# A change to a kernel

A Trainium2 kernel in Tile for eight cores. Each change is traced through the code before it is run; then its result is given, and at the end why.

## The inputs

From the reference program:

~~~python
D_MODEL = 1024
BATCH = 1
SEQ = 1024
DEPTH = 2
N_A = DEPTH // 2
N_B = DEPTH - N_A
HEAD_DIM = 64
N_HEADS = D_MODEL // HEAD_DIM
N_META = 16
BLOCK = 128
PAD = BLOCK - N_META
D_DECAY_LORA = max(32, int(round(1.8 * D_MODEL ** 0.5 / 32)) * 32)
D_AAA_LORA = max(32, int(round(1.8 * D_MODEL ** 0.5 / 32)) * 32)
D_MV_LORA = max(32, int(round(1.3 * D_MODEL ** 0.5 / 32)) * 32)
D_GATE_LORA = max(32, int(round(0.6 * D_MODEL ** 0.8 / 32)) * 32)
D_FF = int(math.ceil(8 * D_MODEL / 3 / 256)) * 256
CONV_WIDTH = 3
GN_EPS = 64e-5
RMS_EPS = 1e-6
kernel_name = "yoco_rwkv7_stickbreaking_hybrid"
~~~

The reference program's inputs, by name, type and shape, before any split over the cores:

~~~text
x: bfloat16 [1, 1024, 1024]
meta_tokens: bfloat16 [16, 1024]
norm_mix_g: bfloat16 [2, 1024]
norm_ffn_g: bfloat16 [2, 1024]
ffn_up: bfloat16 [2, 1024, 5632]
ffn_conv_w: bfloat16 [2, 3, 5632]
ffn_conv_b: bfloat16 [2, 5632]
ffn_down: bfloat16 [2, 2816, 1024]
rw_mix: bfloat16 [1, 6, 1024]
rw_wr: bfloat16 [1, 1024, 1024]
rw_wk: bfloat16 [1, 1024, 1024]
rw_wv: bfloat16 [1, 1024, 1024]
rw_wo: bfloat16 [1, 1024, 1024]
rw_w0: bfloat16 [1, 1024]
rw_w1: bfloat16 [1, 1024, 64]
rw_w2: bfloat16 [1, 64, 1024]
rw_a0: bfloat16 [1, 1024]
rw_a1: bfloat16 [1, 1024, 64]
rw_a2: bfloat16 [1, 64, 1024]
rw_g1: bfloat16 [1, 1024, 160]
rw_g2: bfloat16 [1, 160, 1024]
rw_kk: bfloat16 [1, 1024]
rw_ka: bfloat16 [1, 1024]
rw_rk: bfloat16 [1, 16, 64]
rw_lnx_g: bfloat16 [1, 1024]
rw_lnx_b: bfloat16 [1, 1024]
rw_v0: bfloat16 [0, 1024]
rw_v1: bfloat16 [0, 1024, 32]
rw_v2: bfloat16 [0, 32, 1024]
kv_norm_g: bfloat16 [1024]
sb_wk: bfloat16 [1024, 1024]
sb_wv: bfloat16 [1024, 1024]
sb_wq: bfloat16 [1, 1024, 1024]
sb_wo: bfloat16 [1, 1024, 1024]
final_norm_g: bfloat16 [1024]
~~~

## The kernel

This version passes the check below.

~~~python
from contextlib import ExitStack
import numpy as np
import concourse.bass as bass
from concourse import mybir
from concourse.kernels.custom_comms.mesh import tile_mesh_alltoall_device, tile_mesh_allgather_device
AF = mybir.ActivationFunctionType
OP = mybir.AluOpType
BF = mybir.dt.bfloat16
HF = mybir.dt.float16
F32 = mybir.dt.float32
G8 = [list(range(8))]
L, D, NM, T, NC_ = 1040, 1024, 16, 130, 8
E0 = T + 4
E1 = T + 2
FF, F2 = 2816, 5632
C = 64
NCH = 17
LP = NCH * C
NPAIR = 9
LN2 = float(np.log(2.0))
GN_EPS, RMS_EPS = 64e-5, 1e-6
def input_shard_spec():
    ax = ("core_a", "core_b", "hbm")
    return {
        "rw_kk": (None, ax),
        "rw_ka": (None, ax),
        "rw_rk": (None, ax, None),
        "rw_lnx_g": (None, ax),
        "rw_lnx_b": (None, ax),
    }
def _consts():
    p = np.arange(128)[:, None]
    c = np.arange(128)[None, :]
    same = (p // 64) == (c // 64)
    ident = (p == c).astype(np.float32)
    lt = (same & (p < c)).astype(np.float32)
    le = (same & (p <= c)).astype(np.float32)
    gt = (same & (p > c)).astype(np.float32)
    bones = same.astype(np.float32)
    i64 = ((p % 64) == np.arange(64)[None, :]).astype(np.float32)
    nst = -(p > c).astype(np.float32)
    nstc = -(p <= c).astype(np.float32)
    am = (p < c).astype(np.float32)
    parts = dict(ident=ident, mask=np.concatenate([lt, le, lt, le, gt], 1), bones=bones, i64=i64, nst=nst, nstc=nstc, am=am)
    offs, cols, o = {}, [], 0
    for k, v in parts.items():
        offs[k] = (o, v.shape[1])
        cols.append(v)
        o += v.shape[1]
    return np.ascontiguousarray(np.concatenate(cols, 1).astype(np.float16)), offs
def kernel(tc, ins, outs):
    nc = tc.nc
    V, A, P, PE = nc.vector, nc.scalar, nc.gpsimd, nc.tensor
    pid = nc.partition_id()
    s1 = (pid + 7) // 8
    flip = [0]
    def evac(out, in_):
        flip[0] ^= 1
        if flip[0]:
            A.copy(out, in_)
        else:
            V.tensor_copy(out, in_)
    cnp, coff = _consts()
    cdram = nc.inline_tensor(cnp, name="consts")
    cpool = tc.sbuf_pool(name="cpool", bufs=1)
    wpool = tc.sbuf_pool(name="wpool", bufs=12)
    with cpool as cp, wpool as wp:
        def slab_rows(w2d, k0, n=4, gate=None):
            t = wp.tile([128, 4, 1024], BF, name="slab", tag="slab")
            if gate is not None:
                P.tensor_copy(t[0:1, 0, 0:1], gate)
            nc.sync.dma_start(out=t[:, 0:n, :], in_=w2d[k0 * 128:(k0 + n) * 128, :].rearrange("(k p) n -> p k n", p=128))
            return t
        def slab_cols(w2d, c0):
            t = wp.tile([128, 8, 512], BF, name="slabc", tag="slab")
            nc.sync.dma_start(out=t[:], in_=w2d[:, c0:c0 + 512].rearrange("(k p) n -> p k n", p=128))
            return t
        def two(w2d, gate=None):
            return [slab_rows(w2d, 0, gate=gate), slab_rows(w2d, 4)]
        def ksl(slabs, kt, m):
            return slabs[kt // 4][:, kt % 4, m * 128:(m + 1) * 128]
        cst = cp.tile([128, cnp.shape[1]], HF, name="cst")
        A.dma_start(out=cst[:, 0:128], in_=cdram[:, 0:128])
        A.preload_act_table_set("natural_log_exp_and_others")
        def cc(name):
            o, n = coff[name]
            return cst[:, o:o + n]
        ident = cc("ident")
        identb = cp.tile([128, 128], BF, name="identb")
        V.tensor_copy(identb[:], ident)
        ones = cp.tile([128, 128], BF, name="ones")
        V.memset(ones[:], 1.0)
        mb = cp.tile([128, E0], BF, name="mb")
        V.memset(mb[:], 1.0)
        V.memset(mb[:, 0:2], 0.0)
        epsr = cp.tile([128, 1], F32, name="epsr")
        V.memset(epsr[:], RMS_EPS)
        epsg = cp.tile([128, 1], F32, name="epsg")
        V.memset(epsg[:], GN_EPS)
        bkk = cp.tile([128, 1], F32, name="bkk")
        V.memset(bkk[:], 10.0 * LN2)
        H = cp.tile([128, 8, E0], F32, name="H")
        VT = cp.tile([128, 112], F32, name="VT")
        CV = [cp.tile([128, 4, 44], F32, name=f"CV{i}") for i in range(2)]
        YG = cp.tile([128, 4 + LP], HF, name="YG")
        V.memset(YG[:, 0:4], 0.0)
        rstack = ExitStack()
        rp = rstack.enter_context(tc.sbuf_pool(name="rcv", bufs=1))
        rcv = {}
        for nme in "wakvrg":
            rcv[nme] = rp.tile([128, LP], HF, name=f"r_{nme}")
            P.memset(rcv[nme][:, L:LP], 0.0)
        p1stack = ExitStack()
        p1 = p1stack.enter_context(tc.sbuf_pool(name="p1", bufs=1))
        AR = p1.tile([128, 2, LP], BF, name="AR")
        ARc = AR[:].rearrange("p a (c s) -> p a c s", s=C)
        PP = p1.tile([128, NCH, C + 1], F32, name="PP")
        aF = p1.tile([128, NCH, C], HF, name="aF")
        bt = p1.tile([128, NCH, C], BF, name="bt")
        kt = p1.tile([128, NCH, C], BF, name="kt")
        bh = p1.tile([128, NCH, C], HF, name="bh")
        kh = p1.tile([128, NCH, C], HF, name="kh")
        bvb = p1.tile([128, LP], HF, name="bvb")
        SS = p1.tile([128, NCH + 1, C], HF, name="SS")
        SBD = p1.tile([128, NCH, 128], HF, name="SBD")
        GT = p1.tile([128, NCH, 128], HF, name="GT")
        ch = lambda t: t[:].rearrange("p (c s) -> p c s", s=C)
        fl = lambda t: t[:].rearrange("p c s -> p (c s)")
        rv = {n: ch(rcv[n]) for n in rcv}
        pieces = [(0, 512), (512, 512), (1024, 64)]
        with tc.sbuf_pool(name="p0", bufs=1) as sp, tc.psum_pool(name="q0", bufs=8) as pp:
            def bank(dt=F32):
                return pp.tile([128, 512 if dt is F32 else 1024], dt, name="bk", tag="bk")
            xa = sp.tile([128, 1024], BF, name="xa")
            xm = sp.tile([22, 1024], BF, name="xm")
            offx = nc.s_assert_within(pid * T - 20 * s1, 0, 890, skip_runtime_bounds_check_because="core 0 starts at 0, core 7 at 890")
            xin = ins["x"][0]
            vA = sp.tile([64, 128], BF, name="vA")
            vB = sp.tile([37, 128], BF, name="vB")
            nc.sync.dma_start(out=xa[:], in_=xin[bass.ds(offx, 128), :])
            nc.sync.dma_start(out=xm[0:6, :], in_=xin[bass.ds(offx + 128, 6), :])
            nc.sync.dma_start(out=xm[6:22, :], in_=ins["meta_tokens"][:, :])
            A.dma_start(out=vA[0:16, :], in_=ins["norm_mix_g"][:].flatten().rearrange("(r p) -> r p", p=128))
            A.dma_start(out=vA[16:64, :], in_=ins["rw_mix"][:].flatten().rearrange("(r p) -> r p", p=128))
            w1t = sp.tile([128, 8, 64], BF, name="w1t")
            a1t = sp.tile([128, 8, 64], BF, name="a1t")
            g1t = sp.tile([128, 8, 160], BF, name="g1t")
            w2t = sp.tile([65, 1024], BF, name="w2t")
            a2t = sp.tile([65, 1024], BF, name="a2t")
            g2a = sp.tile([128, 1024], BF, name="g2a")
            g2b = sp.tile([32, 1024], BF, name="g2b")
            nc.sync.dma_start(out=w1t[:], in_=ins["rw_w1"][0].rearrange("(k p) n -> p k n", p=128))
            nc.sync.dma_start(out=a1t[:], in_=ins["rw_a1"][0].rearrange("(k p) n -> p k n", p=128))
            nc.sync.dma_start(out=g1t[:], in_=ins["rw_g1"][0].rearrange("(k p) n -> p k n", p=128))
            nc.sync.dma_start(out=w2t[0:64, :], in_=ins["rw_w2"][0])
            nc.sync.dma_start(out=a2t[0:64, :], in_=ins["rw_a2"][0])
            nc.sync.dma_start(out=w2t[64:65, :], in_=ins["rw_w0"][:])
            nc.sync.dma_start(out=a2t[64:65, :], in_=ins["rw_a0"][:])
            wk = two(ins["rw_wk"][0])
            nc.sync.dma_start(out=cst[:, 128:], in_=cdram[:, 128:])
            for nm, r0, n in (("rw_kk", 32, 1), ("rw_ka", 33, 1), ("rw_rk", 34, 1), ("rw_lnx_g", 35, 1), ("rw_lnx_b", 36, 1), ("norm_ffn_g", 0, 16), ("kv_norm_g", 16, 8), ("final_norm_g", 24, 8)):
                nc.sync.dma_start(out=vB[r0:r0 + n, :], in_=ins[nm][:].flatten().rearrange("(r p) -> r p", p=128))
            wr = two(ins["rw_wr"][0])
            wv = two(ins["rw_wv"][0])
            nc.sync.dma_start(out=g2a[:], in_=ins["rw_g2"][0, 0:128, :])
            nc.sync.dma_start(out=g2b[:], in_=ins["rw_g2"][0, 128:160, :])
            cvr = sp.tile([88, 2, 2, 128], BF, name="cvr")
            for l in range(2):
                nc.sync.dma_start(out=cvr[:, l, 0, :], in_=ins["ffn_conv_w"][l, 0:2, :].flatten().rearrange("(r p) -> r p", p=128))
                nc.sync.dma_start(out=cvr[0:44, l, 1, :], in_=ins["ffn_conv_w"][l, 2, :].rearrange("(r p) -> r p", p=128))
                nc.sync.dma_start(out=cvr[44:88, l, 1, :], in_=ins["ffn_conv_b"][l, :].rearrange("(r p) -> r p", p=128))
            P.memset(kh[:], 1.0)
            P.memset(kh[:, :, 0:1], 0.0)
            P.memset(SBD[:], 0.0)
            P.memset(GT[:], 0.0)
            P.memset(SS[:, 0, :], 0.0)
            P.memset(PP[:, :, 0:1], 1.0)
            sq = sp.tile([128, 1024], BF, name="sq")
            ss = sp.tile([128, 2], F32, name="ss")
            V.memset(ss[:], 1.0)
            A.activation(sq[:], xa[:], AF.Square, accum_out=ss[:, 0:1])
            V.scalar_tensor_tensor(sq[0:22, :], xm[:], 1.0, xm[:], OP.mult, OP.mult, accum_out=ss[0:22, 1:2])
            rs = sp.tile([128, 2], F32, name="rs")
            A.activation(rs[:], ss[:], AF.Ln, scale=1.0 / D, bias=epsr[:])
            A.activation(rs[:], rs[:], AF.Exp, scale=-0.5)
            b = bank(BF)
            PE.transpose(b[:, 0:64], vA[:], identb[0:64, 0:64])
            vt = sp.tile([128, 64], F32, name="vt")
            vtb = sp.tile([128, 64], BF, name="vtb")
            V.tensor_copy(vt[:], b[:, 0:64])
            V.tensor_copy(vtb[:], b[:, 0:64])
            V.tensor_copy(VT[:, 0:16], vt[:, 0:16])
            na = sp.tile([128, 1024], HF, name="na")
            nm_ = sp.tile([22, 1024], HF, name="nm_")
            V.tensor_scalar(na[:], xa[:], rs[:, 0:1], None, OP.mult)
            V.tensor_scalar(nm_[:], xm[:], rs[0:22, 1:2], None, OP.mult)
            def vb(i, n, k=8):
                return vtb[:, i:i + k].unsqueeze(2).to_broadcast([128, k, n])
            xpn = sp.tile([128, 8, 154], HF, name="xpn")
            V.memset(xpn[:, :, 0:4], 0.0)
            b2 = bank(HF)
            for k in range(8):
                PE.transpose(b2[:, k * 22:(k + 1) * 22], nm_[:, k * 128:(k + 1) * 128], ident[0:22, 0:22])
            for q in range(2):
                b = bank(HF)
                for k in range(4 * q, 4 * q + 4):
                    PE.transpose(b[:, (k % 4) * 128:(k % 4 + 1) * 128], na[:, k * 128:(k + 1) * 128], ident)
                if q == 0:
                    V.tensor_tensor(xpn[:, 0:4, 20:148], b[:, 0:512].rearrange("p (k t) -> p k t", k=4), vb(0, 128, 4), OP.mult)
                else:
                    for k in range(4, 8):
                        A.activation(xpn[:, k, 20:148], b[:, (k % 4) * 128:(k % 4 + 1) * 128], AF.Copy, scale=vt[:, k:k + 1])
            b2v = b2[:, 0:176].rearrange("p (k t) -> p k t", k=8)
            V.tensor_tensor(xpn[:, :, 148:154], b2v[:, :, 0:6], vb(0, 6), OP.mult)
            V.tensor_tensor(xpn[:, :, 4:20], b2v[:, :, 6:22], vb(0, 16), OP.mult)
            off = 20 * s1
            ng = sp.tile([128, 8, T], HF, name="ng")
            dx = sp.tile([128, 8, T], HF, name="dx")
            V.tensor_copy(ng[:], xpn[:, :, bass.ds(off + 4, T)])
            V.tensor_tensor(dx[:], xpn[:, :, bass.ds(off + 3, T)], ng[:], OP.subtract)
            def mix_tile():
                return sp.tile([128, 8, T], HF, name="mx", tag="mx", bufs=4)
            def mixed_v(i):
                m = mix_tile()
                for k in range(8):
                    V.scalar_tensor_tensor(m[:, k, :], dx[:, k, :], vt[:, 16 + 8 * i + k:17 + 8 * i + k], ng[:, k, :], OP.mult, OP.add)
                return m
            def mixed_a(i):
                m = mix_tile()
                for k in range(8):
                    A.activation(m[:, k, :], dx[:, k, :], AF.Copy, scale=vt[:, 16 + 8 * i + k:17 + 8 * i + k])
                V.tensor_tensor(m[:], m[:], ng[:], OP.add)
                return m
            def mixed_p(i):
                m = mix_tile()
                P.tensor_tensor(m[:], dx[:], vb(16 + 8 * i, T), OP.mult)
                P.tensor_tensor(m[:], m[:], ng[:], OP.add)
                return m
            sndt = [wp.tile([128, 4096], HF, name="slabh", tag="slab") for _ in range(2)]
            snd = {}
            for i, nme in enumerate("wakrvg"):
                o = (i % 3) * 8 * T
                snd[nme] = sndt[i // 3][:, o:o + 8 * T].rearrange("p (k t) -> p k t", k=8)
            def a2a(nme):
                tile_mesh_alltoall_device(tc, rcv[nme][:, 0:L].rearrange("p (r t) -> p r t", r=8), snd[nme], replica_groups=G8)
            xg = mixed_p(5)
            xw = mixed_v(1)
            xaa = mixed_a(4)
            b = bank()
            for k in range(8):
                PE.matmul(b[0:64, 0:T], w1t[:, k, :], xw[:, k, :], start=(k == 0), stop=(k == 7))
            b2 = bank()
            for k in range(8):
                PE.matmul(b2[0:64, 0:T], a1t[:, k, :], xaa[:, k, :], start=(k == 0), stop=(k == 7))
            tw = sp.tile([65, T], HF, name="tw")
            ta = sp.tile([65, T], HF, name="ta")
            V.memset(tw[64:65, :], 1.0)
            V.memset(ta[64:65, :], 1.0)
            A.activation(tw[0:64, :], b[0:64, 0:T], AF.Tanh)
            A.copy(ta[0:64, :], b2[0:64, 0:T])
            xk = mixed_v(2)
            for nme, w2, tt, sc in (("w", w2t, tw, -0.5 * float(np.exp(-0.5))), ("a", a2t, ta, -0.5)):
                tmp = sp.tile([128, 8, T], F32, name="tmp")
                for g in range(3):
                    m0, n = 3 * g, min(3, 8 - 3 * g)
                    b = bank()
                    for j in range(n):
                        PE.matmul(b[:, j * T:(j + 1) * T], w2[:, (m0 + j) * 128:(m0 + j + 1) * 128], tt[:], start=True, stop=True)
                    A.activation(tmp[:, m0:m0 + n, :], b[:, 0:n * T].rearrange("p (m t) -> p m t", m=n), AF.Tanh, scale=0.5)
                V.tensor_scalar(snd[nme], tmp[:], sc, sc, OP.mult, OP.add)
                a2a(nme)
            b = bank()
            for k in range(8):
                PE.matmul(b[:, 0:T], g1t[:, k, 0:128], xg[:, k, :], start=(k == 0), stop=(k == 7))
            b2 = bank()
            for k in range(8):
                PE.matmul(b2[0:32, 0:T], g1t[:, k, 128:160], xg[:, k, :], start=(k == 0), stop=(k == 7))
            tg1 = sp.tile([128, T], HF, name="tg1")
            tg2 = sp.tile([32, T], HF, name="tg2")
            A.activation(tg1[:], b[:, 0:T], AF.Tanh, scale=0.5)
            A.activation(tg2[:], b2[0:32, 0:T], AF.Tanh, scale=0.5)
            A.preload_act_table_set("natural_log_exp_and_others")
            P.tensor_scalar(tg1[:], tg1[:], 0.5, 0.5, OP.mult, OP.add)
            P.tensor_scalar(tg2[:], tg2[:], 0.5, 0.5, OP.mult, OP.add)
            xr = mixed_p(0)
            xv = mixed_v(3)
            def proj(dst, slabs, src):
                for g in range(3):
                    m0, n = 3 * g, min(3, 8 - 3 * g)
                    b = bank()
                    for j in range(n):
                        for k in range(8):
                            PE.matmul(b[:, j * T:(j + 1) * T], ksl(slabs, k, m0 + j), src[:, k, :], start=(k == 0), stop=(k == 7))
                    evac(dst[:, m0:m0 + n, :], b[:, 0:n * T].rearrange("p (m t) -> p m t", m=n))
            proj(snd["k"], wk, xk)
            a2a("k")
            xpr = sp.tile([128, 8, 154], BF, name="xpr")
            P.memset(xpr[:, :, 0:4], 0.0)
            b = bank(BF)
            for k in range(8):
                PE.transpose(b[:, k * 128:(k + 1) * 128], xa[:, k * 128:(k + 1) * 128], identb[:])
            b2 = bank(BF)
            for k in range(8):
                PE.transpose(b2[:, k * 22:(k + 1) * 22], xm[:, k * 128:(k + 1) * 128], identb[0:22, 0:22])
            A.copy(xpr[:, :, 20:148], b[:].rearrange("p (k t) -> p k t", k=8))
            b2v = b2[:, 0:176].rearrange("p (k t) -> p k t", k=8)
            A.copy(xpr[:, :, 148:154], b2v[:, :, 0:6])
            A.copy(xpr[:, :, 4:20], b2v[:, :, 6:22])
            P.tensor_copy(H[:], xpr[:, :, bass.ds(off, E0)])
            b = bank(BF)
            PE.transpose(b[:, 0:37], vB[:], identb[0:37, 0:37])
            V.tensor_copy(VT[:, 16:53], b[:, 0:37])
            kkv, kav, rkv, lgv, lbv = (VT[:, 48 + i:49 + i] for i in range(5))
            cum = wp.tile([128, 2048], F32, name="slabf", tag="slab")[:, 0:LP]
            Pinv = wp.tile([128, 2048], F32, name="slabf", tag="slab")[:, 0:LP].rearrange("p (c s) -> p c s", s=C)
            rn = wp.tile([128, 2048], F32, name="slabf", tag="slab")[:, 0:LP]
            hb = wp.tile([128, 4096], HF, name="slabh", tag="slab")
            Ph, kkn, nb = (hb[:, i * LP:(i + 1) * LP].rearrange("p (c s) -> p c s", s=C) for i in range(3))
            cumc = cum.rearrange("p (c s) -> p c s", s=C)
            V.tensor_tensor_scan(cum, fl(kh), rcv["w"][:], 0.0, OP.mult, OP.add)
            A.activation(PP[:, :, 1:C + 1], cumc, AF.Exp)
            A.activation(Pinv, cumc, AF.Exp, scale=-1.0)
            V.tensor_tensor(Ph, Pinv, PP[:, :, C:C + 1].to_broadcast([128, NCH, C]), OP.mult)
            kam = sp.tile([128, 2], F32, name="kam")
            V.tensor_scalar(kam[:, 0:1], kav, -1.0, None, OP.mult)
            V.tensor_scalar(kam[:, 1:2], kav, -1.0, 1.0, OP.mult, OP.add)
            t1 = aF
            V.tensor_scalar(fl(t1), rcv["a"][:], kam[:, 0:1], kam[:, 1:2], OP.mult, OP.add)
            proj(snd["r"], wr, xr)
            a2a("r")
            k2 = sp.tile([128, NCH, C], HF, name="k2")
            V.tensor_tensor(k2[:], rv["k"], t1[:], OP.mult)
            ksq = bt
            A.activation(fl(ksq), rcv["k"][:], AF.Square, scale=kkv)
            for o, n in pieces:
                b = bank()
                PE.matmul(b[:, 0:n], cc("bones"), fl(ksq)[:, o:o + n], start=True, stop=True)
                V.tensor_scalar(rn[:, o:o + n], b[:, 0:n], 1e-24, float(2.0 ** 20), OP.max, OP.mult)
            A.activation(rn, rn, AF.Ln)
            A.activation(rn, rn, AF.Exp, scale=-0.5, bias=bkk[:])
            P.tensor_tensor(kh[:], k2[:], Ph, OP.mult)
            V.tensor_tensor(kt[:], k2[:], Pinv, OP.mult)
            V.scalar_tensor_tensor(kkn.rearrange("p c s -> p (c s)"), rcv["k"][:], kkv, rn, OP.mult, OP.mult)
            proj(snd["v"], wv, xv)
            a2a("v")
            V.tensor_tensor(nb, kkn, rv["a"], OP.mult)
            V.tensor_tensor(ARc[:, 0], kkn, PP[:, :, 0:C], OP.mult)
            V.tensor_tensor(bt[:], nb, Pinv, OP.mult)
            V.tensor_tensor(aF[:], kkn, PP[:, :, 0:C], OP.mult)
            P.tensor_tensor(bh[:], nb, Ph, OP.mult)
            for g in range(3):
                m0, n = 3 * g, min(3, 8 - 3 * g)
                b = bank()
                for j in range(n):
                    PE.matmul(b[:, j * T:(j + 1) * T], g2a[:, (m0 + j) * 128:(m0 + j + 1) * 128], tg1[:], start=True, stop=False)
                    PE.matmul(b[:, j * T:(j + 1) * T], g2b[:, (m0 + j) * 128:(m0 + j + 1) * 128], tg2[:], start=False, stop=True)
                evac(snd["g"][:, m0:m0 + n, :], b[:, 0:n * T].rearrange("p (m t) -> p m t", m=n))
            a2a("g")
            wo0 = two(ins["rw_wo"][0], rcv["g"][0:1, 0:1])
            V.tensor_tensor(ARc[:, 1], rv["r"], PP[:, :, 1:C + 1], OP.mult)
            for l in range(2):
                b = bank(BF)
                PE.transpose(b[:, 0:88], cvr[:, l, 0, :], identb[0:88, 0:88])
                PE.transpose(b[:, 88:176], cvr[:, l, 1, :], identb[0:88, 0:88])
                A.copy(CV[l][:], b[:, 0:176].rearrange("p (a m) -> p a m", a=4))
            rk = sp.tile([128, LP], HF, name="rk")
            P.tensor_tensor(ch(rk), rv["r"], k2[:], OP.mult)
            brk = sp.tile([128, 128], HF, name="brk")
            V.tensor_scalar(brk[:], cc("bones"), rkv, None, OP.mult)
            for o, n in pieces:
                b = bank()
                PE.matmul(b[:, 0:n], brk[:], rk[:, o:o + n], start=True, stop=True)
                V.tensor_tensor(bvb[:, o:o + n], b[:, 0:n], rcv["v"][:, o:o + n], OP.mult)
            V.tensor_scalar(bvb[:], bvb[:], lbv, None, OP.add)
        with ExitStack():
            np_ = [128] * 8 + [64]
            flat = lambda t: t[:].rearrange("p c s -> p (c s)")
            btf, ktf, bhf, khf, aFf = flat(bt), flat(kt), flat(bh), flat(kh), flat(aF)
            mones = p1.tile([128, 128], HF, name="mones")
            V.tensor_scalar(mones[:], cc("bones"), 1.0 / 64, None, OP.mult)
            with tc.sbuf_pool(name="p1b", bufs=5) as st, tc.psum_pool(name="q1b", bufs=2) as pp:
                def b1(dt=F32):
                    return pp.tile([128, 512 if dt is F32 else 1024], dt, name="b1", tag="b1")
                def b2(i=None):
                    return pp.tile([128, 2, 512], F32, name="b2", tag="b2", bufs=3)
                load = {"A": 0.0, "V": 0.0}
                def ev(out, in_, cols):
                    ca, cv = load["A"] + cols * 0.83 + 190, load["V"] + cols * 1.04 + 130
                    if ca <= cv:
                        load["A"] = ca
                        A.copy(out, in_)
                    else:
                        load["V"] = cv
                        V.tensor_copy(out, in_)
                def scan_chunk(c, TM, UW):
                    par = c % 2
                    rs_ = slice(64 * par, 64 * par + 64)
                    if c < NCH - 1:
                        b = b1()
                        for h in range(2):
                            hs = slice(64 * h, 64 * h + 64)
                            PE.matmul(b[hs, 0:64], TM[rs_, 2, hs], UW[rs_, h, 0:64], start=True, stop=False, skip_group_check=True)
                            PE.matmul(b[hs, 0:64], TM[rs_, 3, hs], TM[rs_, 0, hs], start=False, stop=False, skip_group_check=True)
                        PE.matmul(b[:, 0:64], GT[:, c, :], SS[:, c, :], start=False, stop=True, skip_group_check=True)
                        V.scalar_tensor_tensor(SS[:, c + 1, :], SS[:, c, :], PP[:, c, C:C + 1], b[:, 0:64], OP.mult, OP.add)
                        load["V"] += 200
                    P.tensor_copy(SBD[0:64, c, 0:64], SS[0:64, c, :])
                    P.tensor_copy(SBD[64:128, c, 64:128], SS[64:128, c, :])
                def finish(g, y):
                    o, n = pieces[g]
                    mu = b1()
                    PE.matmul(mu[:, 0:n], mones[:], y[:, 0:n], start=True, stop=True)
                    V.tensor_tensor(y[:, 0:n], y[:, 0:n], mu[:, 0:n], OP.subtract)
                    y2 = st.tile([128, 512], BF, name="y2", bufs=1)
                    A.activation(y2[:, 0:n], y[:, 0:n], AF.Square)
                    yield
                    va = b1()
                    PE.matmul(va[:, 0:n], mones[:], y2[:, 0:n], start=True, stop=True)
                    rs2 = st.tile([128, 512], F32, name="rs2", bufs=1)
                    A.activation(rs2[:, 0:n], va[:, 0:n], AF.Ln, bias=epsg[:])
                    rs3 = st.tile([128, 512], HF, name="rs3", bufs=1)
                    A.activation(rs3[:, 0:n], rs2[:, 0:n], AF.Exp, scale=-0.5)
                    yield
                    V.scalar_tensor_tensor(y[:, 0:n], y[:, 0:n], lgv, rs3[:, 0:n], OP.mult, OP.mult)
                    P.tensor_tensor(y[:, 0:n], y[:, 0:n], bvb[:, o:o + n], OP.add)
                    P.tensor_tensor(YG[:, 4 + o:4 + o + n], y[:, 0:n], rcv["g"][:, o:o + n], OP.mult)
                ys = [None] * 3
                def pair(p):
                    n = np_[p]
                    t0 = 128 * p
                    nch = n // 64
                    idn = ident[0:n, 0:n]
                    MK = st.tile([128, 2, 512], HF, name="MK", bufs=5)
                    MA = st.tile([128, 2, 128], HF, name="MA", bufs=3)
                    b = b2()
                    bA = b1()
                    for h in range(2):
                        hs = slice(64 * h, 64 * h + 64)
                        ar = AR[hs, :, t0:t0 + n]
                        bv = b[0:n, h, :].rearrange("p (a t) -> p a t", a=4)
                        PE.matmul(bv[:, 0:2, 0:n], btf[hs, t0:t0 + n], ar, start=True, stop=True)
                        PE.matmul(bv[:, 2:4, 0:n], ktf[hs, t0:t0 + n], ar, start=True, stop=True)
                    mk4 = MK[:].rearrange("p h (a t) -> p h a t", a=4)
                    b4 = b[:].rearrange("p h (a t) -> p h a t", a=4)
                    mskv = cc("mask")[:, 0:512].rearrange("p (a t) -> p a t", a=4)
                    for h in range(2):
                        V.tensor_tensor(mk4[0:n, h, :, 0:n], b4[0:n, h, :, 0:n], mskv[0:n, :, 0:n], OP.mult)
                    bAs = [bA, b1()]
                    for h in range(2):
                        hs = slice(64 * h, 64 * h + 64)
                        PE.matmul(bAs[h][0:n, 0:n], AR[hs, 0, t0:t0 + n], btf[hs, t0:t0 + n], start=True, stop=True)
                        V.tensor_tensor(MA[0:n, h, 0:n], bAs[h][0:n, 0:n], cc("mask")[0:n, 512:512 + n], OP.mult)
                    load["V"] += 1800
                    mk = [[MK[0:n, h, o:o + n] for o in range(0, 512, 128)] + [MA[0:n, h, 0:n]] for h in range(2)]
                    yield
                    TM = st.tile([128, 4, 128], HF, name="TM", bufs=5)
                    b = b1(HF)
                    for i, src in enumerate((rcv["v"][:, t0:t0 + n], aFf[:, t0:t0 + n], bhf[:, t0:t0 + n], khf[:, t0:t0 + n])):
                        PE.transpose(b[0:n, i * 128:(i + 1) * 128], src, ident)
                    ev(TM[0:n], b[0:n, 0:512].rearrange("p (a c) -> p a c", a=4), 512)
                    full = n == 128
                    def npev(b, lo, hi):
                        t = st.tile([128, 2, 320], HF, name="NP", bufs=8)
                        if full:
                            ev(t[:, :, lo:hi], b[:, :, lo:hi], 2 * (hi - lo))
                        else:
                            for o in range(lo, 256, 128):
                                ev(t[0:n, :, o:o + n], b[0:n, :, o:o + n], 2 * n)
                            ev(t[0:n, :, 256:320], b[0:n, :, 256:320], 128)
                        return t
                    b = b2()
                    for h in range(2):
                        PE.matmul(b[0:n, h, 0:n], mk[h][0], mk[h][4], start=True, stop=True)
                        PE.matmul(b[0:n, h, 128:128 + n], mk[h][4], mk[h][0], start=True, stop=True)
                        PE.matmul(b[0:n, h, 256:320], idn, cc("i64")[0:n, :], start=True, stop=False)
                        for o in range(0, n, 64):
                            PE.matmul(b[0:n, h, 256:320], idn, mk[h][0][:, o:o + 64], start=False, stop=(o + 64 == n))
                    cur = npev(b, 0, 320)
                    yield
                    for it in range(1, 5):
                        b = b2()
                        last = it == 4
                        for h in range(2):
                            Pm, PT, TT = cur[0:n, h, 0:n], cur[0:n, h, 128:128 + n], cur[0:n, h, 256:320]
                            o = 128 if last else 0
                            PE.matmul(b[0:n, h, o:o + n], PT, Pm, start=True, stop=True)
                            if full and not last:
                                PE.matmul(b[:, h, 128:320], Pm, cur[:, h, 128:320], start=True, stop=False, skip_group_check=True)
                            else:
                                if not last:
                                    PE.matmul(b[0:n, h, 128:128 + n], Pm, PT, start=True, stop=True)
                                PE.matmul(b[0:n, h, 256:320], Pm, TT, start=True, stop=False, skip_group_check=True)
                            PE.matmul(b[0:n, h, 256:320], idn, TT, start=False, stop=True, skip_group_check=True)
                        cur = npev(b, 128 if last else 0, 320)
                        yield
                    b = b2()
                    TF = st.tile([128, 2, 128], HF, name="TF", bufs=4)
                    Xv = st.tile([128, 2, 64], HF, name="Xv", bufs=4)
                    UW = st.tile([128, 2, 128], HF, name="UW", bufs=5)
                    for h in range(2):
                        Pm, TT = cur[0:n, h, 128:128 + n], cur[0:n, h, 256:320]
                        PE.matmul(b[0:n, h, 0:64], Pm, TT, start=True, stop=False)
                        PE.matmul(b[0:n, h, 0:64], idn, TT, start=False, stop=True)
                        PE.matmul(b[0:n, h, 128:192], mk[h][2], TM[0:n, 0, 64 * h:64 * h + 64], start=True, stop=True)
                    for h in range(2):
                        V.tensor_tensor(TF[0:n, h, 0:n].rearrange("p (a t) -> p a t", t=64), b[0:n, h, 0:64].unsqueeze(1).to_broadcast([n, n // 64, 64]), cc("bones")[0:n, 0:n].rearrange("p (a t) -> p a t", t=64), OP.mult)
                    load["V"] += 500
                    ev(Xv[0:n], b[0:n, :, 128:192], 128)
                    yield
                    b = b1()
                    for h in range(2):
                        o = h * 128
                        PE.matmul(b[0:n, o:o + 64], TF[0:n, h, 0:n], Xv[0:n, h, :], start=True, stop=True)
                        PE.matmul(b[0:n, o + 64:o + 128], TF[0:n, h, 0:n], TM[0:n, 1, 64 * h:64 * h + 64], start=True, stop=True)
                    ev(UW[0:n, :, :], b[0:n, 0:256].rearrange("p (a t) -> p a t", a=2), 256)
                    yield
                    if 2 * p < NCH - 1:
                        b = b2()
                        for par in range(2):
                            rs_ = slice(64 * par, 64 * par + 64)
                            for h in range(2):
                                hs = slice(64 * h, 64 * h + 64)
                                PE.matmul(b[hs, par, 0:64], UW[rs_, h, 64:128], TM[rs_, 2, hs], start=True, stop=True)
                        for h in range(2):
                            hs = slice(64 * h, 64 * h + 64)
                            ev(GT[hs, 2 * p:2 * p + 2, hs], b[hs, :, 0:64], 128)
                    bq = b1()
                    for h in range(2):
                        hs = slice(64 * h, 64 * h + 64)
                        PE.matmul(bq[hs, 0:n], UW[0:n, h, 64:128], mk[h][1], start=True, stop=True)
                    Qt = st.tile([128, 128], HF, name="Qt", bufs=5)
                    V.tensor_tensor(Qt[:, 0:n], bq[:, 0:n], AR[:, 1, t0:t0 + n], OP.add)
                    load["V"] += 260
                    yield
                    for c in range(2 * p, 2 * p + nch):
                        scan_chunk(c, TM, UW)
                        yield
                    g = p // 4
                    if p % 4 == 0:
                        ys[g] = st.tile([128, 512], HF, name="ysb", bufs=3)
                    b = b1()
                    o = (p % 4) * 128
                    for h in range(2):
                        hs = slice(64 * h, 64 * h + 64)
                        PE.matmul(b[hs, 0:n], UW[0:n, h, 0:64], mk[h][1], start=True, stop=False, skip_group_check=True)
                        PE.matmul(b[hs, 0:n], TM[0:n, 0, hs], mk[h][3], start=False, stop=False, skip_group_check=True)
                    for j in range(nch):
                        PE.matmul(b[:, 64 * j:64 * j + 64], SBD[:, 2 * p + j, :], Qt[:, 64 * j:64 * j + 64], start=False, stop=(j == nch - 1), skip_group_check=True)
                    ev(ys[g][:, o:o + n], b[:, 0:n], n)
                    if p % 4 == 3 or p == NPAIR - 1:
                        yield
                        yield from finish(g, ys[g])
                live, nxt, tick = [], 0, 0
                while live or nxt < NPAIR:
                    if nxt < NPAIR and tick % 3 == 0:
                        live.append(pair(nxt))
                        nxt += 1
                    tick += 1
                    for gen in list(live):
                        try:
                            next(gen)
                        except StopIteration:
                            live.remove(gen)
        p1stack.close()
        rstack.close()
        def a2a_tokens(sp, src_ap, ne, name):
            snd = sp.tile([128, 8, ne], HF, name="snd" + name)
            V.tensor_copy(snd[:], src_ap)
            r = sp.tile([128, 8, ne], HF, name="rcv" + name)
            tile_mesh_alltoall_device(tc, r[:], snd[:], replica_groups=G8)
            return r
        def windows(buf, start, ne):
            a = buf[:, start:start + ne].unsqueeze(1).to_broadcast([128, 8, ne])
            return bass.AP(a.tensor, a.offset, [a.ap[0], [T, 8], [1, ne]])
        def add_proj(sp, bank, slabs, src, hv, ne):
            for g in range(3):
                m0, n = 3 * g, min(3, 8 - 3 * g)
                b = bank()
                for j in range(n):
                    for k in range(8):
                        PE.matmul(b[:, j * ne:(j + 1) * ne], ksl(slabs, k, m0 + j), src[:, k, :], start=(k == 0), stop=(k == 7))
                V.tensor_tensor(hv[:, m0:m0 + n, :], hv[:, m0:m0 + n, :], b[:, 0:n * ne].rearrange("p (m t) -> p m t", m=n), OP.add)
        def rstd(sp, bank, hv, ne):
            b = bank()
            sq = sp.tile([128, 8, E0], BF, name="sqn")
            for q in range(2):
                A.activation(sq[:, 4 * q:4 * q + 4, 0:ne], hv[:, 4 * q:4 * q + 4, :], AF.Square)
                for k in range(4 * q, 4 * q + 4):
                    PE.matmul(b[:, 0:ne], ones[:], sq[:, k, 0:ne], start=(k == 0), stop=(k == 7))
            r = sp.tile([128, E0], F32, name="rstd")
            A.activation(r[:, 0:ne], b[:, 0:ne], AF.Ln, scale=1.0 / D, bias=epsr[:])
            A.activation(r[:, 0:ne], r[:, 0:ne], AF.Exp, scale=-0.5)
            return r
        def normed(out, hv, r, gi, ne):
            for k in range(8):
                V.scalar_tensor_tensor(out[:, k, :], hv[:, k, :], VT[:, gi + k:gi + k + 1], r[:, 0:ne], OP.mult, OP.mult)
        def ffn(lay, hv, ne, mask):
            no = ne - 2
            up, dn = ins["ffn_up"][lay], ins["ffn_down"][lay]
            cb = {}
            for i in (0, 5, 6, 1, 7, 2, 8, 3, 9, 4, 10):
                cb[i] = slab_cols(up, 512 * i)
            dsl = [slab_rows(dn, 4 * i, min(4, 22 - 4 * i)) for i in range(6)]
            with tc.sbuf_pool(name="ff", bufs=1) as sp, tc.psum_pool(name="fq", bufs=5) as pp:
                def bank():
                    return pp.tile([128, 512], F32, name="bk", tag="bk")
                r = rstd(sp, bank, hv, ne)
                if mask is not None:
                    V.tensor_tensor(r[:, 0:ne], r[:, 0:ne], mask, OP.mult)
                hn = sp.tile([128, 8, ne], HF, name="hn")
                normed(hn, hv, r, 16 + 8 * lay, ne)
                act = sp.tile([128, 22, no], HF, name="act")
                acc = [pp.tile([128, 512], F32, name=f"acc{i}", bufs=1) for i in range(3)]
                w = CV[lay]
                def conv(m):
                    b = bank()
                    for k in range(8):
                        PE.matmul(b[:, 0:ne], cb[m // 4][:, k, (m % 4) * 128:(m % 4) * 128 + 128], hn[:, k, :], start=(k == 0), stop=(k == 7))
                    t = sp.tile([128, no], F32, name="cv", bufs=6)
                    A.activation(t[:], b[:, 2:ne], AF.Identity, scale=w[:, 2, m:m + 1], bias=w[:, 3, m:m + 1])
                    V.scalar_tensor_tensor(t[:], b[:, 1:ne - 1], w[:, 1, m:m + 1], t[:], OP.mult, OP.add)
                    V.scalar_tensor_tensor(t[:], b[:, 0:no], w[:, 0, m:m + 1], t[:], OP.mult, OP.add)
                    return t
                for i in range(22):
                    tg = conv(i)
                    tv = conv(22 + i)
                    sg = sp.tile([128, no], F32, name="sg", bufs=4)
                    A.activation(sg[:], tg[:], AF.Silu)
                    V.tensor_tensor(act[:, i, :], sg[:], tv[:], OP.mult)
                    for m in range(8):
                        PE.matmul(acc[m // 3][:, (m % 3) * no:(m % 3) * no + no], dsl[i // 4][:, i % 4, m * 128:(m + 1) * 128], act[:, i, :], start=(i == 0 and m % 3 == 0), stop=(i == 21), skip_group_check=True)
                ho = hv[:, :, 2:ne]
                for g in range(3):
                    n = min(3, 8 - 3 * g)
                    V.tensor_tensor(ho[:, 3 * g:3 * g + n, :], ho[:, 3 * g:3 * g + n, :], acc[g][:, 0:n * no].rearrange("p (m t) -> p m t", m=n), OP.add)
            return ho
        with tc.sbuf_pool(name="w0", bufs=1) as sp, tc.psum_pool(name="w0q", bufs=4) as pp:
            bank = lambda: pp.tile([128, 512], F32, name="bk", tag="bk")
            yr = a2a_tokens(sp, windows(YG, 0, E0), E0, "y")
            add_proj(sp, bank, wo0, yr, H, E0)
        _d=nc.dram_tensor('dbg_H1',[128, 8, 134],F32,kind='Internal')
        nc.gpsimd.dma_start(out=_d[:],in_=H[:])
        h2 = ffn(0, H, E0, None)
        _d=nc.dram_tensor('dbg_H2',[128, 8, 132],F32,kind='Internal')
        nc.gpsimd.dma_start(out=_d[:],in_=h2)
        wsb = {"k": two(ins["sb_wk"]), "v": two(ins["sb_wv"]), "q": two(ins["sb_wq"][0])}
        rstack = ExitStack()
        rp = rstack.enter_context(tc.sbuf_pool(name="rcv1", bufs=1))
        rcv = {n: rp.tile([128, L], HF, name=f"r1_{n}") for n in "kvq"}
        with tc.sbuf_pool(name="qk", bufs=1) as sp, tc.psum_pool(name="qkp", bufs=4) as pp:
            bank = lambda: pp.tile([128, 512], F32, name="bk", tag="bk")
            ho = h2[:, :, 2:E1]
            r = rstd(sp, bank, ho, T)
            xkv = sp.tile([128, 8, T], HF, name="xkv")
            xq = sp.tile([128, 8, T], HF, name="xq")
            normed(xkv, ho, r, 32, T)
            normed(xq, ho, r, 8, T)
            for nme, src in (("k", xkv), ("q", xq), ("v", xkv)):
                dst = sp.tile([128, 8, T], HF, name="s1" + nme)
                for g in range(3):
                    m0, n = 3 * g, min(3, 8 - 3 * g)
                    b = bank()
                    for j in range(n):
                        for k in range(8):
                            PE.matmul(b[:, j * T:(j + 1) * T], ksl(wsb[nme], k, m0 + j), src[:, k, :], start=(k == 0), stop=(k == 7))
                    bv = b[:, 0:n * T].rearrange("p (m t) -> p m t", m=n)
                    if nme == "q":
                        A.mul(dst[:, m0:m0 + n, :], bv, 0.125)
                    else:
                        evac(dst[:, m0:m0 + n, :], bv)
                tile_mesh_alltoall_device(tc, rcv[nme][:].rearrange("p (r t) -> p r t", r=8), dst[:], replica_groups=G8)
        wo1 = two(ins["sb_wo"][0], rcv["v"][0:1, 0:1])
        groups = [(0, 384), (384, 384), (768, 272)]
        OG = rp.tile([128, 2 + L], HF, name="OG")
        V.memset(OG[:, 0:2], 0.0)
        with tc.sbuf_pool(name="at", bufs=1) as sp, tc.psum_pool(name="atq", bufs=3) as pp:
            vtok = sp.tile([128, 9, 128], HF, name="vtok")
            for g in range(2):
                ks = range(8 * g, min(9, 8 * g + 8))
                b = pp.tile([128, 1024], HF, name="O", bufs=2)
                for k in ks:
                    n = min(128, L - 128 * k)
                    PE.transpose(b[0:n, (k % 8) * 128:(k % 8) * 128 + 128], rcv["v"][:, 128 * k:128 * k + n], ident)
                n = 128 if g == 0 else 16
                V.tensor_copy(vtok[0:n, ks[0]:ks[-1] + 1, :], b[0:n, 0:128 * len(ks)].rearrange("p (k c) -> p k c", c=128))
            am2 = cc("am").unsqueeze(1).to_broadcast([128, 2, 128])
            units = {}
            for q0, qn in groups:
                for kb in range((q0 + qn - 1) // 128, -1, -1):
                    kn = min(128, L - 128 * kb)
                    qs = max(q0, 128 * kb)
                    n = q0 + qn - qs
                    diag = 128 * kb >= q0
                    dn_ = min(128, n)
                    z = pp.tile([128, 2, 512], F32, name="z2")
                    for h in range(2):
                        hs = slice(64 * h, 64 * h + 64)
                        PE.matmul(z[0:kn, h, 0:n], rcv["k"][hs, 128 * kb:128 * kb + kn], rcv["q"][hs, qs:qs + n], start=True, stop=True)
                    s32 = sp.tile([128, 2, 384], F32, name="s32", bufs=3)
                    A.activation(s32[0:kn, :, 0:n], z[0:kn, :, 0:n], AF.Softplus)
                    ls = sp.tile([128, 2, n], HF, name=f"ls{q0}_{kb}")
                    sb_ = sp.tile([128, 2, n], HF, name=f"sb{q0}_{kb}")
                    V.tensor_tensor(ls[0:kn], z[0:kn, :, 0:n], s32[0:kn, :, 0:n], OP.subtract)
                    if diag:
                        P.tensor_tensor(sb_[0:kn, :, 0:dn_], s32[0:kn, :, 0:dn_], am2[0:kn, :, 0:dn_], OP.mult)
                        if n > dn_:
                            P.tensor_copy(sb_[0:kn, :, dn_:n], s32[0:kn, :, dn_:n])
                    else:
                        P.tensor_copy(sb_[0:kn], s32[0:kn, :, 0:n])
                    units[q0, kb] = (kn, qs, n, diag, dn_, ls, sb_)
            state = []
            for q0, qn in groups:
                state.append(dict(q0=q0, qn=qn, kbs=list(range((q0 + qn - 1) // 128, -1, -1)), first=True))
            def step(sd):
                q0, qn = sd["q0"], sd["qn"]
                if sd["first"]:
                    sd["D"] = pp.tile([128, 2, 512], F32, name="z2")
                    sd["O"] = pp.tile([128, 512], F32, name="O", bufs=2)
                kb = sd["kbs"].pop(0)
                kn, qs, n, diag, dn_, ls, sb_ = units[q0, kb]
                Dt, O = sd["D"], sd["O"]
                c0 = qs - q0
                for h in range(2):
                    PE.matmul(Dt[:, h, c0:qn], cc("nst")[0:kn, :], sb_[0:kn, h, :], start=sd["first"], stop=True, skip_group_check=True)
                e = sp.tile([128, 2, 384], F32, name="e", bufs=3)
                V.tensor_tensor(e[0:kn, :, 0:n], Dt[0:kn, :, c0:qn], ls[0:kn], OP.add)
                if kb > 0:
                    for h in range(2):
                        PE.matmul(Dt[:, h, c0:qn], cc("nstc")[0:kn, :], sb_[0:kn, h, :], start=False, stop=True, skip_group_check=True)
                wt = sp.tile([128, 2, 384], HF, name="wt", bufs=3)
                A.activation(wt[0:kn, :, 0:n], e[0:kn, :, 0:n], AF.Exp)
                if diag:
                    P.tensor_tensor(wt[0:kn, :, 0:dn_], wt[0:kn, :, 0:dn_], am2[0:kn, :, 0:dn_], OP.mult)
                for h in range(2):
                    hs = slice(64 * h, 64 * h + 64)
                    PE.matmul(O[hs, c0:qn], vtok[0:kn, kb, hs], wt[0:kn, h, 0:n], start=sd["first"], stop=True, skip_group_check=True)
                sd["first"] = False
                if not sd["kbs"]:
                    evac(OG[:, 2 + q0:2 + q0 + qn], O[:, 0:qn])
                    return False
                return True
            live = [state[2], state[1]]
            rest = [state[0]]
            while live:
                nl = []
                for sd in live:
                    if step(sd):
                        nl.append(sd)
                    elif rest:
                        nl.append(rest.pop(0))
                live = nl
        _d=nc.dram_tensor('dbg_OG',[128, 1040],BF,kind='Internal')
        nc.gpsimd.dma_start(out=_d[:],in_=OG[:,2:2+L])
        with tc.sbuf_pool(name="w1", bufs=1) as sp, tc.psum_pool(name="w1q", bufs=4) as pp:
            bank = lambda: pp.tile([128, 512], F32, name="bk", tag="bk")
            orr = a2a_tokens(sp, windows(OG, 0, E1), E1, "o")
            add_proj(sp, bank, wo1, orr, h2, E1)
        rstack.close()
        _d=nc.dram_tensor('dbg_H3',[128, 8, 132],F32,kind='Internal')
        nc.gpsimd.dma_start(out=_d[:],in_=h2)
        mb1 = cp.tile([128, E1], BF, name="mb1")
        V.tensor_copy(mb1[:], mb[:, bass.ds(2 * s1, E1)])
        h4 = ffn(1, h2, E1, mb1[:])
        with tc.sbuf_pool(name="fin", bufs=1) as sp, tc.psum_pool(name="finq", bufs=4) as pp:
            bank = lambda dt=F32: pp.tile([128, 512 if dt is F32 else 1024], dt, name="bk", tag="bk")
            r = rstd(sp, bank, h4, T)
            fn = sp.tile([128, 8, T], BF, name="fn")
            normed(fn, h4, r, 40, T)
            om = sp.tile([128, 1024], BF, name="om")
            o2 = sp.tile([2, 1024], BF, name="o2")
            b, b2 = bank(BF), bank(BF)
            for k in range(8):
                PE.transpose(b[:, k * 128:(k + 1) * 128], fn[:, k, 0:128], identb[:])
                PE.transpose(b2[0:2, k * 128:(k + 1) * 128], fn[:, k, 128:130], identb[:])
            V.tensor_copy(om[:], b[:])
            A.copy(o2[:], b2[0:2, :])
            ga = sp.tile([128, 8, 1024], BF, name="ga")
            g2_ = sp.tile([2, 8, 1024], BF, name="g2_")
            tile_mesh_allgather_device(tc, ga[:], om[:], "R p f -> S p R f", replica_groups=G8)
            tile_mesh_allgather_device(tc, g2_[:], o2[:], "R p f -> S p R f", replica_groups=G8)
            out = outs[0][0]
            nc.sync.dma_start(out=out[0:112, :], in_=ga[16:128, 0, :])
            for r_ in range(1, 8):
                (nc.sync if r_ % 2 else A).dma_start(out=out[130 * r_ - 16:130 * r_ + 112, :], in_=ga[:, r_, :])
            for r_ in range(8):
                (nc.sync if r_ % 2 else A).dma_start(out=out[130 * r_ + 112:130 * r_ + 114, :], in_=g2_[:, r_, :])
~~~

## The check

Each version is built for the chip and then run in the instruction-level simulator with its race detector on. The run must end, and the outputs must be finite and agree with the reference within bounds. A version can fail by a data race, a semaphore race, a deadlock, NaN or inf, wrong values, a read of memory that it has not written, or a refusal by the build. The simulator fills memory that was never written with NaN and refuses most reads of bytes that still belong to an earlier tile. Tile gives a tile its slot at its first write; tiles of one tag take their slots in the order in which the code first writes them, while other ready work may be reordered; a deadlock over slots is found when the kernel is built. The race detector takes semaphore waits and drains, with what follows from them, as order. Queue order serves between TensorE's matmuls and transposes, except in the row-tile case below; on another engine it does not order a compute instruction's write after an earlier compute instruction's read, whatever the distance. It also counts as data races, when nothing orders them, two engines on one PSUM bank and 32-partition quadrant, reads included; two matmuls from different row tiles of one tiling mode into one bank and quadrant; and two Pool instructions in which different Q7 cores both read or both write the same 16 partitions, the cores being counted from each operand's start partition. A wait on an engine's compute instruction covers its earlier compute instructions. Most reads of SBUF or PSUM bytes last written under another tensor's name are refused, padding included.

## Change 1, to the kernel above

~~~diff
--- before.py
+++ after.py
@@ -128,7 +128,8 @@
         fl = lambda t: t[:].rearrange("p c s -> p (c s)")
         rv = {n: ch(rcv[n]) for n in rcv}
         pieces = [(0, 512), (512, 512), (1024, 64)]
-        with tc.sbuf_pool(name="p0", bufs=1) as sp, tc.psum_pool(name="q0", bufs=8) as pp:
+        ET = mybir.EngineType
+        with tc.sbuf_pool(name="p0", bufs=1) as sp, tc.psum_pool(name="q0", bufs=8) as pp, tc.manual_schedule(engines={ET.PE, ET.Activation, ET.DVE, ET.SP}):
             def bank(dt=F32):
                 return pp.tile([128, 512 if dt is F32 else 1024], dt, name="bk", tag="bk")
             xa = sp.tile([128, 1024], BF, name="xa")
@@ -157,11 +158,17 @@
             nc.sync.dma_start(out=w2t[64:65, :], in_=ins["rw_w0"][:])
             nc.sync.dma_start(out=a2t[64:65, :], in_=ins["rw_a0"][:])
             wk = two(ins["rw_wk"][0])
+            wr = [slab_rows(ins["rw_wr"][0], 0)]
             nc.sync.dma_start(out=cst[:, 128:], in_=cdram[:, 128:])
-            for nm, r0, n in (("rw_kk", 32, 1), ("rw_ka", 33, 1), ("rw_rk", 34, 1), ("rw_lnx_g", 35, 1), ("rw_lnx_b", 36, 1), ("norm_ffn_g", 0, 16), ("kv_norm_g", 16, 8), ("final_norm_g", 24, 8)):
+            wr.append(slab_rows(ins["rw_wr"][0], 4))
+            def vec(nm, r0, n):
                 nc.sync.dma_start(out=vB[r0:r0 + n, :], in_=ins[nm][:].flatten().rearrange("(r p) -> r p", p=128))
-            wr = two(ins["rw_wr"][0])
-            wv = two(ins["rw_wv"][0])
+            for i, nm in enumerate(("rw_kk", "rw_ka", "rw_rk", "rw_lnx_g", "rw_lnx_b")):
+                vec(nm, 32 + i, 1)
+            wv = [slab_rows(ins["rw_wv"][0], 0)]
+            for nm, r0, n in (("norm_ffn_g", 0, 16), ("kv_norm_g", 16, 8), ("final_norm_g", 24, 8)):
+                vec(nm, r0, n)
+            wv.append(slab_rows(ins["rw_wv"][0], 4))
             nc.sync.dma_start(out=g2a[:], in_=ins["rw_g2"][0, 0:128, :])
             nc.sync.dma_start(out=g2b[:], in_=ins["rw_g2"][0, 128:160, :])
             cvr = sp.tile([88, 2, 2, 128], BF, name="cvr")
@@ -175,14 +182,6 @@
             P.memset(GT[:], 0.0)
             P.memset(SS[:, 0, :], 0.0)
             P.memset(PP[:, :, 0:1], 1.0)
-            sq = sp.tile([128, 1024], BF, name="sq")
-            ss = sp.tile([128, 2], F32, name="ss")
-            V.memset(ss[:], 1.0)
-            A.activation(sq[:], xa[:], AF.Square, accum_out=ss[:, 0:1])
-            V.scalar_tensor_tensor(sq[0:22, :], xm[:], 1.0, xm[:], OP.mult, OP.mult, accum_out=ss[0:22, 1:2])
-            rs = sp.tile([128, 2], F32, name="rs")
-            A.activation(rs[:], ss[:], AF.Ln, scale=1.0 / D, bias=epsr[:])
-            A.activation(rs[:], rs[:], AF.Exp, scale=-0.5)
             b = bank(BF)
             PE.transpose(b[:, 0:64], vA[:], identb[0:64, 0:64])
             vt = sp.tile([128, 64], F32, name="vt")
@@ -190,6 +189,15 @@
             V.tensor_copy(vt[:], b[:, 0:64])
             V.tensor_copy(vtb[:], b[:, 0:64])
             V.tensor_copy(VT[:, 0:16], vt[:, 0:16])
+            sq = sp.tile([128, 1024], BF, name="sq")
+            ss = sp.tile([128, 2], F32, name="ss")
+            V.memset(ss[:], 1.0)
+            A.activation(sq[:], xa[:], AF.Square, accum_out=ss[:, 0:1])
+            sq2 = sp.tile([22, 1024], BF, name="sq2")
+            V.scalar_tensor_tensor(sq2[:], xm[:], 1.0, xm[:], OP.mult, OP.mult, accum_out=ss[0:22, 1:2])
+            rs = sp.tile([128, 2], F32, name="rs")
+            A.activation(rs[:], ss[:], AF.Ln, scale=1.0 / D, bias=epsr[:])
+            A.activation(rs[:], rs[:], AF.Exp, scale=-0.5)
             na = sp.tile([128, 1024], HF, name="na")
             nm_ = sp.tile([22, 1024], HF, name="nm_")
             V.tensor_scalar(na[:], xa[:], rs[:, 0:1], None, OP.mult)
@@ -260,7 +268,7 @@
             A.copy(ta[0:64, :], b2[0:64, 0:T])
             xk = mixed_v(2)
             for nme, w2, tt, sc in (("w", w2t, tw, -0.5 * float(np.exp(-0.5))), ("a", a2t, ta, -0.5)):
-                tmp = sp.tile([128, 8, T], F32, name="tmp")
+                tmp = sp.tile([128, 8, T], F32, name="tmp", bufs=2)
                 for g in range(3):
                     m0, n = 3 * g, min(3, 8 - 3 * g)
                     b = bank()
~~~

### Trace

**1. Inventory.**
- Hunk 1 adds `ET = mybir.EngineType` and `tc.manual_schedule(engines={ET.PE, ET.Activation, ET.DVE, ET.SP})` around the p0/q0 block. Pool stays free.
- Hunk 2 reorders loads on `nc.sync`: the two `wr` and two `wv` slabs are interleaved with the `cst` tail and the `vB` rows. Touches tag "slab" (12 slots) and `vB`.
- Hunks 3 and 4 move the `sq`/`ss`/`rs` statistics behind the `vA` transpose and add `sq2` [22,1024] BF.
- Hunk 5 gives `tmp` [128,8,130] F32 `bufs=2`.

**2. Hunk 1, order.** Could four engines held in code order block each other? Code order puts every producer before its consumer, so a cycle would need a slot wait pointing forward. PSUM tag "bk" has 8 slots, each first written by PE, and its readers (for example `V.tensor_copy(vt[:], b[:, 0:64])`) appear before the eighth later `bank()` is filled. Tag "mx" has 4 slots: xg, xw, xaa, xk. The fifth, `xr = mixed_p(0)`, can take the slot of xw, whose last reader is the `w1t` matmul loop, earlier in PE's order. The sixth, xv, can take that of xaa, read by the `a1t` loop. Both point backwards. The body of `tile_mesh_alltoall_device` is not printed; its calls keep their order on all cores.

**3. Hunk 2, slots.** First writes of "slab" in order: wk0, wk1, wr0, wr1, wv0, wv1 (6), the first `sndt` tile at `snd["w"]` (7), cum (8), Pinv (9), hb (10), the second `sndt` tile at `proj(snd["r"], wr, xr)` (11), rn (12). Then `wo0 = two(..., rcv["g"][0:1, 0:1])` needs a 13th and 14th. wk0 and wk1 were last read in `proj(snd["k"], wk, xk)`, earlier on PE, so two slots come free. Each interleaved `slab_rows` call still targets its own tile. No wait points forward here.

**4. Hunk 2, `vB`.** Is any row lost by the split? `enumerate` gives i = 0..4, so rows 32, 33, 34, 35, 36; the second loop writes 0:16, 16:24 and 24:32. All 37 rows are written before `PE.transpose(b[:, 0:37], vB[:], ...)`. The `cst` tail, columns 128 to 1343, is still loaded before its first use, `cc("bones")`. Complete.

**5. Hunks 3 and 4, data.** `V.memset(ss[:], 1.0)` precedes both accumulator writes, and Tile tracks that overwrite. ACT writes column 0 over 128 rows and DVE writes rows 0:22 of column 1; rows 22:128 of column 1 keep 1.0, so `Ln` reads written bytes throughout. `sq2` is written in full by its instruction and never read afterwards. Its inputs are two BF16 tensors at partition 0, with the output at partition 0: legal for DVE, and no quadrant difference arises. `vt`, `vtb` and `VT[:, 0:16]` do not depend on the moved lines. No value changes.

**6. Hunk 5, data.** Trip "w" writes m tiles 0..2, 3..5, 6..7 into slot 0; trip "a" writes the same ranges into slot 1. `V.tensor_scalar(snd[nme], tmp[:], ...)` reads all 8 of its own slot. Values agree with before. What remains is the price: 8 × 130 × 4 = 4160 bytes per partition, plus 2048 for `sq2`.

**7. Space, outer pools.** The Trainium skill's SBUF page gives 224 KiB per partition less 16 KiB of descriptor scratch, about 208 KiB, or 212992 bytes. A tile with few partitions is charged on every partition's range. With tiles padded to 32 bytes:
- cp: cst 1344 × 2 = 2688; identb and ones 512; mb 288; three eps tiles 96; H 4288; VT 448; CV 1408; YG 2208; the later mb1 288. Sum 12224.
- wp: 12 × 8192 = 98304.
- rcv: 6 × 2176 = 13056.
- p1: AR 4352; PP 17 × 65 × 4 = 4420, padded to 4448; aF, bt, kt, bh, kh 10880; bvb 2176; SS 2304; SBD and GT 8704; the later mones 256. Sum 33120.

Together 156704. All four pools are open while p0 is open: `p1stack.close()` and `rstack.close()` come after the p0 block.

**8. Space, p0.** Before the change:
- xa, xm 4096; vA, vB 512; w1t, a1t 2048; g1t 2560; w2t, a2t, g2a, g2b 8192; cvr 1024. Running 18432.
- sq 2048; ss, rs 64; vt, vtb 384; na, nm_ 4096; xpn 2464; ng, dx 4160. Running 31648.
- mx 4 × 2080 = 8320; tw, ta 576; tmp 4160; tg1, tg2 576; xpr 2464; kam 32; k2, rk 4352; brk 256. Sum 52384.

The old total is 156704 + 52384 = 209088, which leaves 3904 bytes and agrees with a version that builds. The new p0 is 52384 + 2048 + 4160 = 58592, total 215296, which is 2304 bytes above 212992.

**9. Does something absorb the excess?** Leaving out mb1 and mones (544 bytes), which are first written after p0, gives 214752, still 1760 over. Padding accounts for a few hundred bytes in all, so dropping it does not close the gap either. `sq2` has its own name and so its own tag; it does not share the slot of `sq`. `[22,1024]` costs the full 2048 bytes per partition. "slab" is charged for all 12 slots, and twelve tiles do claim it in step 3. No line closes a pool early. The remaining doubt is whether the builder's limit is exactly 208 KiB, the stated figure being approximate, and whether a pool's tags are all reserved at once.

**10. Forecast.** The reordered loads, moved statistics and held order show no race, unwritten read or slot cycle. The fault met first, at build time, is space: the second `tmp` buffer plus `sq2` take 6208 bytes where about 3904 remained. The expected outcome is a refusal by the build for lack of SBUF. A pass would follow only if the allocator has more room than the 208 KiB figure.

Verdict before the run: the build refuses it (chance of passing: 27 in 100).

### Result

The version was refused by the build.

~~~text
ValueError: Not enough space for pool "p0" with 57.21875 kb per partition, max_allocated=0 in MemoryType.SB. There was 54.8125 kb per partition left
Pool allocated at kernel.py:132
~~~

## Trying a fix

Step 8 found it: its p0 total of 58592 bytes is the message's 57.21875 kb, against 54.8125 kb (56128 bytes) left, so 2464 bytes are missing. `bufs=2` and `sq2` set it off. Scratch outputs that nobody reads, `sq` and `sq2`, can lie in `na` and `nm_`.

~~~diff
--- before.py
+++ after.py
@@ -190,15 +190,13 @@
             V.tensor_copy(vtb[:], b[:, 0:64])
             V.tensor_copy(VT[:, 0:16], vt[:, 0:16])
-            sq = sp.tile([128, 1024], BF, name="sq")
+            na = sp.tile([128, 1024], HF, name="na")
+            nm_ = sp.tile([22, 1024], HF, name="nm_")
             ss = sp.tile([128, 2], F32, name="ss")
             V.memset(ss[:], 1.0)
-            A.activation(sq[:], xa[:], AF.Square, accum_out=ss[:, 0:1])
-            sq2 = sp.tile([22, 1024], BF, name="sq2")
-            V.scalar_tensor_tensor(sq2[:], xm[:], 1.0, xm[:], OP.mult, OP.mult, accum_out=ss[0:22, 1:2])
+            A.activation(na[:], xa[:], AF.Square, accum_out=ss[:, 0:1])
+            V.scalar_tensor_tensor(nm_[:], xm[:], 1.0, xm[:], OP.mult, OP.mult, accum_out=ss[0:22, 1:2])
             rs = sp.tile([128, 2], F32, name="rs")
             A.activation(rs[:], ss[:], AF.Ln, scale=1.0 / D, bias=epsr[:])
             A.activation(rs[:], rs[:], AF.Exp, scale=-0.5)
-            na = sp.tile([128, 1024], HF, name="na")
-            nm_ = sp.tile([22, 1024], HF, name="nm_")
             V.tensor_scalar(na[:], xa[:], rs[:, 0:1], None, OP.mult)
             V.tensor_scalar(nm_[:], xm[:], rs[0:22, 1:2], None, OP.mult)
~~~

Dropping `sq` and `sq2` takes 4096 bytes from p0: 54496 bytes, or 53.21875 kb, against 54.8125 kb left, so it fits with 1632 bytes over. Both squares precede `rs`, on which the real writes of `na` and `nm_` depend already, so no new order arises, and the two engines still write separate tiles. The sums stay in the F32 `ss`. The risk is a fault hidden so far: a cycle or race under the held order of four engines with the unprinted collective body. Chance of passing: 82 in 100.

The patched version passed the check.

The run confirms that p0 fits and that no fault was hidden behind the space error; the patched version was not run on a chip. The patch cures the fault: 4096 bytes are really freed. It gives up no part of the change: `tmp` keeps `bufs=2`, and the scratch outputs of ACT and DVE stay in separate tiles. No run tested a hunk alone, so none is proven by itself.

## Why change 1 failed

A pool opened while others are open must fit whole into what they leave, with every tag counted at its full number of buffers, whatever its tiles' lifetimes, unless tiles are placed with `offset=`. The message states the first half; that the padded sum of all of p0's tags equals its figure bears out the second. `cp`, `wp`, `rcv` and `p1` are all open at that point.

Before the change p0 took 52384 bytes and left 3744. One `tmp` served both trips, and the 22-row squares went into rows of `sq`. Removing only `sq` or only `sq2` would still leave p0 416 bytes over (not run).

On a chip. The build refuses this version, so no program exists and nothing reaches a chip.

The trace in hindsight. Steps 7 to 9 decided it: the trace's count for p0 is exact.

The room was 160 bytes too large. Step 8's "leaves 3904 bytes" should be 3744, and its "2304 bytes above 212992" should be an excess of 2464, since 56128 is left, not 56288. Step 9's "still 1760 over" rests on the same limit. Step 10 repeats "about 3904 remained". The printed code does not show where the 160 go.

Both doubts of step 9 are settled as far as the message goes: a pool's tags are reserved together, and the room left for p0 is 160 bytes less than 208 KiB minus the trace's count of the outer pools. Steps 2 to 6 found no other fault; the patched version shares those lines, except that `na` and `nm_` stand in for `sq` and `sq2`. The collective's body was left out.

To carry over. When a change adds a tile name, raises `bufs` or enlarges the largest tile of a tag, sum that pool's tags in padded bytes, each at its full number of buffers, against the room that the pools already open leave, charging a tile of few rows its full row bytes on every partition. Check in the same way each pool that is opened while the changed one is still open.
